# A change to a kernel

A Trainium2 kernel in Tile. Each change is traced through the code before it is run; then its result is given, and at the end why.

## The inputs

From the reference program:

~~~python
D_MODEL = 2048
BATCH = 1
SEQ = 256
DEPTH = 1
MEM_LEN = 256
BRANCH_W = D_MODEL // 2
N_BRANCH = 4
MOBA_HEADS = 8
MOBA_HEAD_DIM = BRANCH_W // MOBA_HEADS
MOBA_BLOCK = 256
MOBA_TOPK = 3
MOBA_Q_CHUNK = 16
CONV_WIDTH = 3
DSA_HEADS = 8
DSA_HEAD_DIM = BRANCH_W // DSA_HEADS
IDX_HEADS = 4
IDX_DIM = 64
DSA_TOPK_MAX = 256
DSA_Q_CHUNK = 64
MEM_HEADS = 4
MEM_HEAD_DIM = BRANCH_W // MEM_HEADS
EPS = 1e-6
SPLIT_SIZES = (BRANCH_W,) * 14 + (IDX_HEADS * IDX_DIM, IDX_DIM, IDX_HEADS) + (D_MODEL,) * N_BRANCH
IN_COLS = 14 * BRANCH_W + IDX_HEADS * IDX_DIM + IDX_DIM + IDX_HEADS + N_BRANCH * D_MODEL
kernel_name = 'hybrid_moba_conv_dsa_memory_gated'
_drawn_inputs = setup_inputs
def setup_inputs(seed: int = 0) -> dict:
    key = jax.random.key(seed)
    ks = jax.random.split(key, 11)
    f32 = jnp.float32
    x = jax.random.normal(ks[0], (BATCH, SEQ, D_MODEL), f32)
    mem = jax.random.normal(ks[1], (BATCH, MEM_LEN, D_MODEL), f32)
    ln_g = 1.0 + 0.02 * jax.random.normal(ks[2], (DEPTH, D_MODEL), f32)
    w_in = jax.random.normal(ks[3], (DEPTH, D_MODEL, IN_COLS), f32) * D_MODEL ** -0.5
    conv_w = jax.random.normal(ks[4], (DEPTH, CONV_WIDTH, BRANCH_W), f32) * CONV_WIDTH ** -0.5
    conv_b = 0.02 * jax.random.normal(ks[5], (DEPTH, BRANCH_W), f32)
    mem_ln_g = 1.0 + 0.02 * jax.random.normal(ks[6], (DEPTH, D_MODEL), f32)
    w_mem_kv = jax.random.normal(ks[7], (DEPTH, D_MODEL, 2 * BRANCH_W), f32) * D_MODEL ** -0.5
    w_branch = jax.random.normal(ks[8], (DEPTH, N_BRANCH, BRANCH_W, D_MODEL), f32) * BRANCH_W ** -0.5
    w_out = jax.random.normal(ks[9], (DEPTH, D_MODEL, D_MODEL), f32) * D_MODEL ** -0.5
    final_g = 1.0 + 0.02 * jax.random.normal(ks[10], (D_MODEL,), f32)
    return {'x': x, 'mem': mem, 'ln_g': ln_g, 'w_in': w_in, 'conv_w': conv_w, 'conv_b': conv_b,
            'mem_ln_g': mem_ln_g, 'w_mem_kv': w_mem_kv, 'w_branch': w_branch, 'w_out': w_out,
            'final_g': final_g}
def setup_inputs(seed=0):
    import zlib
    import numpy as np
    out = dict(_drawn_inputs(seed))
    spreads = {}
    factors = {'ln_g': 3.618, 'conv_b': 34.32, 'mem_ln_g': 24.45, 'final_g': 8.206}
    for name, (base, spread) in spreads.items():
        noise = np.random.default_rng([zlib.crc32(name.encode()), seed]).standard_normal(out[name].shape)
        drawn = base * np.exp(spread * noise) if base else spread * noise
        out[name] = __import__('jax').numpy.asarray(drawn.astype(out[name].dtype))
    for name, factor in factors.items():
        out[name] = (out[name] * factor).astype(out[name].dtype)
    return out
~~~

## The kernel

This version passes the check below.

~~~python
from contextlib import ExitStack
import concourse.bass as bass
import concourse.tile as tile
from concourse import mybir
from concourse.masks import make_identity
from concourse._compat import with_exitstack
F32 = mybir.dt.float32
F32R = mybir.dt.float32r
AF = mybir.ActivationFunctionType
ALU = mybir.AluOpType
AX = mybir.AxisListType
P = 128
T = 256
D = 2048
W = 1024
KC = D // P
NB = 512
EPS = 1e-6
NEG = -1e30
TAKEN = -3e38
A_Q, A_K, A_V, A_G = 0, W, 2 * W, 3 * W
C_B, C_C, C_H, C_G = 4 * W, 5 * W, 6 * W, 7 * W
S_Q, S_K, S_V, S_G = 8 * W, 9 * W, 10 * W, 11 * W
M_Q, M_G = 12 * W, 13 * W
I_ALL = 14 * W
N_IDX = 324
R_0 = 14 * W + N_IDX
BR_A, BR_C, BR_S, BR_M = 0, 1, 2, 3
TOPK = 64
@with_exitstack
def hybrid_kernel(ctx, tc, x, xT, mem, memT, ln_g, mem_ln_g, w_in, conv_w, conv_b, w_mem_kv,
                  w_branch, w_out, final_g, out):
    nc = tc.nc
    PS = bass.MemoryType.PSUM
    const = ctx.enter_context(tc.tile_pool(name="const", bufs=1))
    big = ctx.enter_context(tc.tile_pool(name="big", bufs=1))
    rawp = ctx.enter_context(tc.tile_pool(name="rawp", bufs=3))
    spl = ctx.enter_context(tc.tile_pool(name="spl", bufs=4))
    tmp = ctx.enter_context(tc.tile_pool(name="tmp", bufs=2))
    ps_acc = ctx.enter_context(tc.tile_pool(name="ps_acc", bufs=2, space=PS))
    ps_s = ctx.enter_context(tc.tile_pool(name="ps_s", bufs=2, space=PS))
    ps_1 = ctx.enter_context(tc.tile_pool(name="ps_1", bufs=1, space=PS))
    g_x = const.tile([P, KC], F32, name="g_x")
    g_m = const.tile([P, KC], F32, name="g_m")
    cw = const.tile([P, 3, 8], F32, name="cw")
    cb = const.tile([P, 8], F32, name="cb")
    nc.scalar.dma_start(out=g_x, in_=ln_g)
    nc.gpsimd.dma_start(out=g_m, in_=mem_ln_g)
    nc.gpsimd.dma_start(out=cw, in_=conv_w)
    nc.gpsimd.dma_start(out=cb, in_=conv_b)
    ident = const.tile([P, P], F32, name="ident")
    make_identity(nc, ident)
    mhalf = const.tile([P, 2], F32, name="mhalf")
    nc.gpsimd.memset(mhalf, -0.5)
    mask_a = const.tile([P, 384], F32, name="mask_a")
    nc.gpsimd.memset(mask_a, 0.0)
    nc.gpsimd.affine_select(out=mask_a[:, 0:128], in_=mask_a[:, 0:128], compare_op=ALU.is_ge,
                            fill=NEG, base=0, pattern=[[-1, 128]], channel_multiplier=1)
    nc.gpsimd.affine_select(out=mask_a[:, 128:384], in_=mask_a[:, 128:384], compare_op=ALU.is_ge,
                            fill=NEG, base=128, pattern=[[-1, 256]], channel_multiplier=1)
    def split_weights(src, nk, c, fine=False):
        raw = rawp.tile([P, 4, NB], F32, name="raw", tag="raw")[:, :nk, :c]
        v = src.rearrange("(k p) c -> p k c", p=P)
        step = 1 if fine else nk
        for k in range(0, nk, step):
            nc.sync.dma_start(out=raw[:, k:k + step], in_=v[:, k:k + step])
        parts = []
        for k0 in range(0, nk, 2):
            hi = spl.tile([P, 2, NB], F32R, name="hi", tag="hi")[:, :, :c]
            lo = spl.tile([P, 2, NB], F32R, name="lo", tag="lo")[:, :, :c]
            s = 1 if fine else 2
            for k in range(0, 2, s):
                nc.scalar.copy(out=hi[:, k:k + s], in_=raw[:, k0 + k:k0 + k + s])
                nc.vector.tensor_sub(out=lo[:, k:k + s], in0=raw[:, k0 + k:k0 + k + s],
                                     in1=hi[:, k:k + s].bitcast(F32))
            parts += [(hi[:, k], lo[:, k], k0 + k) for k in range(2)]
        return parts
    def split_tokens(src, g, hi, lo, k0, nk, fine=False):
        raw = rawp.tile([P, 4, NB], F32, name="raw", tag="raw")[:, :nk, :T]
        v = src[k0 * P:(k0 + nk) * P].rearrange("(k p) t -> p k t", p=P)
        step = 1 if fine else nk
        for k in range(0, nk, step):
            nc.sync.dma_start(out=raw[:, k:k + step], in_=v[:, k:k + step])
        for k in range(nk):
            gs = g[:, k0 + k:k0 + k + 1]
            nc.scalar.activation(out=hi[:, k0 + k], in_=raw[:, k], func=AF.Copy, scale=gs)
            nc.vector.scalar_tensor_tensor(out=lo[:, k0 + k], in0=raw[:, k], scalar=gs,
                                           in1=hi[:, k0 + k].bitcast(F32),
                                           op0=ALU.mult, op1=ALU.subtract)
    def split(hi, lo, src):
        nc.scalar.copy(out=hi, in_=src)
        nc.vector.tensor_sub(out=lo, in0=src, in1=hi.bitcast(F32))
    def project_t(src, ah, al, c, nk=KC, hook=None):
        acc = ps_acc.tile([P, 4, T], F32, name="acc", tag="acc")
        for q in range(nk // 4):
            if hook is not None:
                hook(q)
            for hi, lo, k in split_weights(src[q * 512:(q + 1) * 512], 4, c, hook is not None and q == 0):
                k += q * 4
                last = k == nk - 1
                for j, c0 in enumerate(range(0, c, P)):
                    c1 = min(c0 + P, c)
                    o = acc[:c1 - c0, j, :]
                    nc.tensor.matmul(o, lhsT=hi[:, c0:c1], rhs=ah[:, k], start=(k == 0 and j % 2 == 0),
                                     stop=False, skip_group_check=True)
                    nc.tensor.matmul(o, lhsT=hi[:, c0:c1], rhs=al[:, k], start=False,
                                     stop=False, skip_group_check=True)
                    nc.tensor.matmul(o, lhsT=lo[:, c0:c1], rhs=ah[:, k], start=False,
                                     stop=last, skip_group_check=True)
        return acc
    def project(src, ah, al, nk=KC):
        acc = ps_acc.tile([P, 2, NB], F32, name="acc", tag="acc")
        for q in range(nk // 4):
            for hi, lo, k in split_weights(src[q * 512:(q + 1) * 512], 4, NB):
                k += q * 4
                for t in range(2):
                    ts = slice(t * P, (t + 1) * P)
                    nc.tensor.matmul(acc[:, t], lhsT=ah[:, k, ts], rhs=hi, start=(k == 0), stop=False)
                    nc.tensor.matmul(acc[:, t], lhsT=ah[:, k, ts], rhs=lo, start=False, stop=False)
                    nc.tensor.matmul(acc[:, t], lhsT=al[:, k, ts], rhs=hi, start=False, stop=(k == nk - 1))
        return acc
    def inv_rms(src, name):
        ss = const.tile([P, 2], F32, name=name + "_ss")
        for t in range(2):
            raw = rawp.tile([P, D], F32, name="raw", tag="raw")
            nc.sync.dma_start(out=raw, in_=src[t * P:(t + 1) * P])
            nc.scalar.activation(out=raw, in_=raw, func=AF.Square, accum_out=ss[:, t:t + 1])
        col = const.tile([P, 2], F32, name=name + "_col")
        nc.vector.tensor_scalar(ss, ss, 1.0 / D, EPS, op0=ALU.mult, op1=ALU.add)
        nc.gpsimd.tensor_tensor(out=col, in0=ss, in1=mhalf, op=ALU.pow)
        row = const.tile([P, T], F32, name=name + "_row")
        pr = ps_s.tile([P, T], F32, name="pr", tag="s")
        for t in range(2):
            nc.tensor.transpose(pr[:, t * P:(t + 1) * P], col[:, t:t + 1].to_broadcast([P, P]), ident)
        nc.vector.tensor_copy(out=row, in_=pr)
        return col, row
    def rows(r, n):
        return r.unsqueeze(1).to_broadcast([P, n, T])
    x_h = big.tile([P, KC, T], F32R, name="x_h", tag="xh")
    x_l = big.tile([P, KC, T], F32R, name="x_l", tag="xl")
    def w_cols(c0, c=NB):
        return w_in[:, c0:c0 + c]
    stats = {}
    def to_heads(name, c0, hook=None, src=None, ah=None, al=None, row="x"):
        dst = big.tile([P, 8, T], F32, name=name, tag=name)
        for b in range(2):
            s = w_cols(c0 + b * NB) if src is None else src[:, c0 + b * NB:c0 + (b + 1) * NB]
            acc = project_t(s, x_h if ah is None else ah, x_l if al is None else al, NB,
                            hook=hook if b == 0 else None)
            if row not in stats:
                stats[row] = inv_rms(x, "x")
            nc.vector.tensor_mul(dst[:, 4 * b:4 * b + 4], acc, rows(stats[row][1], 4))
        return dst
    def to_gate(c0):
        dst = to_heads("gt", c0)
        for b in range(2):
            s = dst[:, 4 * b:4 * b + 4]
            nc.scalar.activation(out=s, in_=s, func=AF.Silu)
        return dst
    def to_values(c0, src=None, ah=None, al=None, row="x"):
        dst = big.tile([P, 2, W], F32, name="vv", tag="vv")
        for b in range(2):
            s = w_cols(c0 + b * NB) if src is None else src[:, c0 + b * NB:c0 + (b + 1) * NB]
            acc = project(s, x_h if ah is None else ah, x_l if al is None else al)
            for t in range(2):
                nc.vector.tensor_scalar(dst[:, t, b * NB:(b + 1) * NB], acc[:, t],
                                        stats[row][0][:, t:t + 1], None, op0=ALU.mult)
        return dst
    def gate_y(yp, gt, y_h, y_l, c):
        yt = tmp.tile([P, 2, T], F32, name="yt")
        nc.vector.tensor_mul(yt, yp, gt[:, c:c + 2])
        split(y_h[:, c:c + 2], y_l[:, c:c + 2], yt)
    def y_parts():
        return (big.tile([P, 8, T], F32R, name="y_h", tag="yh"),
                big.tile([P, 8, T], F32R, name="y_l", tag="yl"))
    def masked_attention(q, k, v, gt, mask):
        y_h, y_l = y_parts()
        scale = P ** -0.5
        yp = None
        for h in range(8):
            s = ps_s.tile([P, 384], F32, name="s", tag="s")
            nc.tensor.matmul(s[:, 0:128], lhsT=q[:, h, 0:128], rhs=k[:, h, 0:128], start=True, stop=True)
            nc.tensor.matmul(s[:, 128:384], lhsT=q[:, h, 128:256], rhs=k[:, h, :], start=True, stop=True)
            sm = tmp.tile([P, 384], F32, name="sm")
            nc.vector.scalar_tensor_tensor(out=sm, in0=s, scalar=scale, in1=mask, op0=ALU.mult, op1=ALU.add)
            st = tmp.tile([P, 3, 2], F32, name="st")
            pr = tmp.tile([P, 512], F32, name="pr")[:, :384]
            for t, cs in ((0, slice(0, 128)), (1, slice(128, 384))):
                nc.vector.tensor_reduce(out=st[:, 0, t:t + 1], in_=sm[:, cs], axis=AX.X, op=ALU.max, negate=True)
                nc.scalar.activation(out=pr[:, cs], in_=sm[:, cs], func=AF.Exp, bias=st[:, 0, t:t + 1],
                                     accum_out=st[:, 1, t:t + 1])
            nc.vector.reciprocal(st[:, 2], st[:, 1])
            for t, cs in ((0, slice(0, 128)), (1, slice(128, 384))):
                nc.vector.tensor_scalar(pr[:, cs], pr[:, cs], st[:, 2, t:t + 1], None, op0=ALU.mult)
            pp = ps_1.tile([P, 512], F32, name="pp", tag="pp")[:, :384]
            for i in range(3):
                nc.tensor.transpose(pp[:, i * P:(i + 1) * P], pr[:, i * P:(i + 1) * P], ident)
            pt = tmp.tile([P, 512], F32, name="pt")[:, :384]
            nc.scalar.copy(out=pt, in_=pp)
            if h % 2 == 0:
                yp = ps_1.tile([P, 2, T], F32, name="yp", tag="yp")
            hs = slice(h * P, (h + 1) * P)
            nc.tensor.matmul(yp[:, h % 2, :], lhsT=v[:, 0, hs], rhs=pt[:, 0:256], start=True, stop=False,
                             skip_group_check=True)
            nc.tensor.matmul(yp[:, h % 2, 128:256], lhsT=v[:, 1, hs], rhs=pt[:, 256:384], start=False,
                             stop=True, skip_group_check=True)
            if h % 2 == 1:
                gate_y(yp, gt, y_h, y_l, h - 1)
        return y_h, y_l
    def memory_attention(q, k, v, gt):
        y_h, y_l = y_parts()
        scale = 256 ** -0.5
        for h in range(4):
            s = ps_s.tile([P, 2, T], F32, name="s", tag="s")
            for t in range(2):
                for c in range(2):
                    nc.tensor.matmul(s[:, t], lhsT=q[:, 2 * h + c, t * P:(t + 1) * P], rhs=k[:, 2 * h + c],
                                     start=(c == 0), stop=(c == 1))
            st = tmp.tile([P, 3, 2], F32, name="st")
            nc.vector.tensor_reduce(out=st[:, 2], in_=s, axis=AX.X, op=ALU.max, negate=True)
            nc.vector.tensor_scalar(st[:, 0], st[:, 2], scale, None, op0=ALU.mult)
            pr = tmp.tile([P, 512], F32, name="pr").rearrange("p (t m) -> p t m", t=2)
            for t in range(2):
                nc.scalar.activation(out=pr[:, t], in_=s[:, t], func=AF.Exp, bias=st[:, 0, t:t + 1],
                                     scale=scale, accum_out=st[:, 1, t:t + 1])
            nc.vector.reciprocal(st[:, 2], st[:, 1])
            for t in range(2):
                nc.vector.tensor_scalar(pr[:, t], pr[:, t], st[:, 2, t:t + 1], None, op0=ALU.mult)
            pp = ps_1.tile([P, 512], F32, name="pp", tag="pp").rearrange("p (m t) -> p m t", m=2)
            for t in range(2):
                for m in range(2):
                    nc.tensor.transpose(pp[:, m, t * P:(t + 1) * P], pr[:, t, m * P:(m + 1) * P], ident)
            pt = tmp.tile([P, 512], F32, name="pt").rearrange("p (m t) -> p m t", m=2)
            nc.scalar.copy(out=pt, in_=pp)
            yp = ps_1.tile([P, 2, T], F32, name="yp", tag="yp")
            for c in range(2):
                c0 = h * 256 + c * P
                for m in range(2):
                    nc.tensor.matmul(yp[:, c], lhsT=v[:, m, c0:c0 + P], rhs=pt[:, m], start=(m == 0),
                                     stop=(m == 1))
            gate_y(yp, gt, y_h, y_l, 2 * h)
        return y_h, y_l
    def indexer():
        acc = project_t(w_cols(I_ALL, N_IDX), x_h, x_l, N_IDX)
        row = stats["x"][1]
        iq = const.tile([P, 2, T], F32, name="iq")
        nc.vector.tensor_mul(iq, acc[:, 0:2], rows(row, 2))
        ikw = const.tile([68, T], F32, name="ikw")
        nc.vector.tensor_mul(ikw, acc[0:68, 2], row[0:68])
        ikp = const.tile([P, 2, T], F32, name="ikp")
        nc.gpsimd.memset(ikp, 0.0)
        nc.gpsimd.dma_start(out=ikp[0:64, 0], in_=ikw[0:64])
        nc.gpsimd.dma_start(out=ikp[64:128, 1], in_=ikw[0:64])
        wp = ps_1.tile([P, 512], F32, name="pp", tag="pp")
        for t in range(2):
            nc.tensor.transpose(wp[:, t * 68:(t + 1) * 68], ikw[:, t * P:(t + 1) * P], ident[0:68, 0:68])
        wi = const.tile([P, 2, 4], F32, name="wi")
        for t in range(2):
            nc.vector.tensor_scalar(wi[:, t], wp[:, t * 68 + 64:t * 68 + 68], 64 ** -0.5 * 4 ** -0.5, None,
                                    op0=ALU.mult)
        mask = const.tile([P, 384], F32, name="mask_s")
        score = const.tile([P, 384], F32, name="score")
        m8 = const.tile([P, 8], F32, name="m8")
        for j in range(4):
            lg = ps_s.tile([P, 384], F32, name="s", tag="s")
            nc.tensor.matmul(lg[:, 0:128], lhsT=iq[:, j // 2, 0:128], rhs=ikp[:, j % 2, 0:128], start=True, stop=True)
            nc.tensor.matmul(lg[:, 128:384], lhsT=iq[:, j // 2, 128:256], rhs=ikp[:, j % 2], start=True, stop=True)
            rl = tmp.tile([P, 384], F32, name="sm")
            nc.scalar.activation(out=rl, in_=lg, func=AF.Relu)
            for t, cs in ((0, slice(0, 128)), (1, slice(128, 384))):
                w = wi[:, t, j:j + 1]
                if j == 0:
                    nc.vector.tensor_scalar(score[:, cs], rl[:, cs], w, 0.0, op0=ALU.mult, op1=ALU.add)
                else:
                    nc.vector.scalar_tensor_tensor(out=score[:, cs], in0=rl[:, cs], scalar=w, in1=score[:, cs],
                                                   op0=ALU.mult, op1=ALU.add)
        nc.vector.tensor_add(score, score, mask_a)
        for cs in (slice(0, 128), slice(128, 384)):
            for _ in range(TOPK // 8):
                nc.vector.max(out=m8, in_=score[:, cs])
                nc.vector.match_replace(out=score[:, cs], in_to_replace=m8, in_values=score[:, cs], imm_value=TAKEN)
        nc.vector.tensor_scalar(mask, score, -2e38, NEG, op0=ALU.is_gt, op1=ALU.mult)
        nc.vector.tensor_tensor(out=mask, in0=mask, in1=mask_a, op=ALU.min)
        return mask
    state = {"merged": None}
    def gates(b):
        sig = big.tile([P, 4, 2, NB], F32, name="sig", tag="m16b")
        for j in range(4):
            acc = project(w_cols(R_0 + b * D + j * NB), x_h, x_l)
            for t in range(2):
                nc.scalar.activation(out=sig[:, j, t], in_=acc[:, t], func=AF.Sigmoid,
                                     scale=stats["x"][0][:, t:t + 1])
        return sig
    def merge(b, sig, y_h, y_l, after=None):
        first = state["merged"] is None
        if first:
            state["merged"] = big.tile([P, 2, D], F32, name="merged", tag="m16a")
        merged = state["merged"]
        for j in range(4):
            acc = project(w_branch[b][:, j * NB:(j + 1) * NB], y_h, y_l, nk=8)
            dst = merged[:, :, j * NB:(j + 1) * NB]
            if first:
                nc.vector.tensor_mul(dst, acc, sig[:, j])
            else:
                nc.vector.tensor_mul(sig[:, j], acc, sig[:, j])
                nc.vector.tensor_add(dst, dst, sig[:, j])
            if after is not None:
                after(j)
    def load_x(q):
        split_tokens(xT, g_x, x_h, x_l, 4 * q, 4, fine=(q == 0))
    q = to_heads("qt", M_Q, hook=load_x)
    gt = to_gate(M_G)
    m_h = big.tile([P, KC, T], F32R, name="m_h", tag="m16a")
    m_l = big.tile([P, KC, T], F32R, name="m_l", tag="m16b")
    for qq in range(4):
        split_tokens(memT, g_m, m_h, m_l, 4 * qq, 4)
    stats["m"] = inv_rms(mem, "m")
    k = to_heads("kt", 0, src=w_mem_kv, ah=m_h, al=m_l, row="m")
    v = to_values(W, src=w_mem_kv, ah=m_h, al=m_l, row="m")
    y = memory_attention(q, k, v, gt)
    sig = gates(BR_M)
    merge(BR_M, sig, *y)
    mask_s = indexer()
    q = to_heads("qt", S_Q)
    k = to_heads("kt", S_K)
    v = to_values(S_V)
    gt = to_gate(S_G)
    y = masked_attention(q, k, v, gt, mask_s)
    sig = gates(BR_S)
    merge(BR_S, sig, *y)
    q = to_heads("qt", A_Q)
    k = to_heads("kt", A_K)
    v = to_values(A_V)
    gt = to_gate(A_G)
    y = masked_attention(q, k, v, gt, mask_a)
    sig = gates(BR_A)
    merge(BR_A, sig, *y)
    row = stats["x"][1]
    cc = to_heads("qt", C_C)
    u = big.tile([P, 8, T + 2], F32, name="u", tag="kt")
    nc.gpsimd.memset(u[:, :, 0:2], 0.0)
    for b in range(2):
        acc = project_t(w_cols(C_H + b * NB), x_h, x_l, NB)
        us, cs = u[:, 4 * b:4 * b + 4, 2:], cc[:, 4 * b:4 * b + 4]
        nc.vector.tensor_mul(cs, cs, rows(row, 4))
        nc.vector.tensor_mul(us, acc, cs)
    for c in range(8):
        o = cc[:, c]
        nc.vector.tensor_scalar(o, u[:, c, 2:], cw[:, 2, c:c + 1], cb[:, c:c + 1], op0=ALU.mult, op1=ALU.add)
        for i in (1, 0):
            nc.vector.scalar_tensor_tensor(out=o, in0=u[:, c, i:i + T], scalar=cw[:, i, c:c + 1], in1=o,
                                           op0=ALU.mult, op1=ALU.add)
    bt = to_heads("vv", C_B)
    for b in range(2):
        s = slice(4 * b, 4 * b + 4)
        nc.vector.tensor_mul(bt[:, s], bt[:, s], cc[:, s])
    gt = to_gate(C_G)
    y_h, y_l = y_parts()
    for b in range(2):
        s = slice(4 * b, 4 * b + 4)
        nc.vector.tensor_mul(bt[:, s], bt[:, s], gt[:, s])
        split(y_h[:, s], y_l[:, s], bt[:, s])
    sig = gates(BR_C)
    mt_h = big.tile([P, KC, T], F32R, name="mt_h", tag="xh")
    mt_l = big.tile([P, KC, T], F32R, name="mt_l", tag="xl")
    def transposed(j):
        merged = state["merged"]
        for c in range(4 * j, 4 * j + 4, 2):
            pm = ps_s.tile([P, 2, T], F32, name="s", tag="s")
            for i in range(2):
                for t in range(2):
                    nc.tensor.transpose(pm[:, i, t * P:(t + 1) * P],
                                        merged[:, t, (c + i) * P:(c + i + 1) * P], ident)
            split(mt_h[:, c:c + 2], mt_l[:, c:c + 2], pm)
    merge(BR_C, sig, y_h, y_l, after=transposed)
    xr = [big.tile([P, D], F32, name=f"xr{t}", tag=tag) for t, tag in ((0, "qt"), (1, "kt"))]
    fg = big.tile([P, D], F32, name="fg", tag="vv")
    junk = big.tile([P, NB], F32, name="junk", tag="gt")
    for t in range(2):
        nc.gpsimd.dma_start(out=xr[t], in_=x[t * P:(t + 1) * P])
    nc.gpsimd.dma_start(out=fg, in_=final_g.partition_broadcast(P))
    ss = const.tile([P, 2, 4], F32, name="o_ss")
    for n in range(4):
        ns = slice(n * NB, (n + 1) * NB)
        acc = project(w_out[:, ns], mt_h, mt_l)
        for t in range(2):
            nc.vector.tensor_add(xr[t][:, ns], acc[:, t], xr[t][:, ns])
            nc.scalar.activation(out=junk, in_=xr[t][:, ns], func=AF.Square, accum_out=ss[:, t, n:n + 1])
            if n < 3:
                nc.gpsimd.tensor_tensor(out=xr[t][:, ns], in0=xr[t][:, ns], in1=fg[:, ns], op=ALU.mult)
            else:
                nc.vector.tensor_mul(xr[t][:, ns], xr[t][:, ns], fg[:, ns])
    tot = const.tile([P, 2], F32, name="o_tot")
    inv = const.tile([P, 2], F32, name="o_inv")
    for t in range(2):
        nc.vector.tensor_reduce(out=tot[:, t:t + 1], in_=ss[:, t], axis=AX.X, op=ALU.add)
        nc.vector.tensor_scalar(tot[:, t:t + 1], tot[:, t:t + 1], 1.0 / D, EPS, op0=ALU.mult, op1=ALU.add)
        nc.gpsimd.tensor_tensor(out=inv[:, t:t + 1], in0=tot[:, t:t + 1], in1=mhalf[:, 0:1], op=ALU.pow)
        nc.vector.tensor_scalar(xr[t][:, :W], xr[t][:, :W], inv[:, t:t + 1], None, op0=ALU.mult)
        nc.sync.dma_start(out=out[t * P:(t + 1) * P, :W], in_=xr[t][:, :W])
        nc.scalar.activation(out=xr[t][:, W:], in_=xr[t][:, W:], func=AF.Copy, scale=inv[:, t:t + 1])
        nc.scalar.dma_start(out=out[t * P:(t + 1) * P, W:], in_=xr[t][:, W:])
def kernel(x, mem, ln_g, w_in, conv_w, conv_b, mem_ln_g, w_mem_kv, w_branch, w_out, final_g):
    import numpy as np
    import concourse.bacc as bacc
    from concourse.bass_utils import run_bass_kernel_spmd
    def columns(v):
        return v.reshape(-1, P).T
    arrays = {
        "x": x[0], "xT": x[0].T, "mem": mem[0], "memT": mem[0].T,
        "ln_g": columns(ln_g[0]), "mem_ln_g": columns(mem_ln_g[0]),
        "w_in": w_in[0],
        "conv_w": conv_w[0].reshape(3, 8, P).transpose(2, 0, 1), "conv_b": columns(conv_b[0]),
        "w_mem_kv": w_mem_kv[0], "w_branch": w_branch[0], "w_out": w_out[0], "final_g": final_g,
    }
    arrays = {f"in_{n}": np.ascontiguousarray(a) for n, a in arrays.items()}
    nc = bacc.Bacc("TRN2", target_bir_lowering=False, num_devices=1)
    args = [nc.dram_tensor(n, a.shape, mybir.dt.from_np(a.dtype), kind="ExternalInput").ap()
            for n, a in arrays.items()]
    args.append(nc.dram_tensor("out_0", (T, D), F32, kind="ExternalOutput").ap())
    with tile.TileContext(nc) as tc:
        hybrid_kernel(tc, *args)
    r = run_bass_kernel_spmd(nc, [arrays], core_ids=[0])
    return r.results[0]["out_0"].reshape(x.shape)
~~~

## The check

Each version is built for the chip and then run in the instruction-level simulator with its race detector on. The run must end, and the outputs must be finite and agree with the reference within bounds. A version can fail by a data race, a semaphore race, a deadlock, NaN or inf, wrong values, a read of memory that it has not written, or a refusal by the build. The simulator fills memory that was never written with NaN and refuses most reads of bytes that still belong to an earlier tile. Tile gives a tile its slot at its first write; tiles of one tag take their slots in the order in which the code first writes them, while other ready work may be reordered; a deadlock over slots is found when the kernel is built.

## Change 1, to the kernel above

~~~diff
--- before.py
+++ after.py
@@ -44,7 +44,7 @@
     g_m = const.tile([P, KC], F32, name="g_m")
     cw = const.tile([P, 3, 8], F32, name="cw")
     cb = const.tile([P, 8], F32, name="cb")
-    nc.scalar.dma_start(out=g_x, in_=ln_g)
+    nc.gpsimd.dma_start(out=g_x, in_=ln_g)
     nc.gpsimd.dma_start(out=g_m, in_=mem_ln_g)
     nc.gpsimd.dma_start(out=cw, in_=conv_w)
     nc.gpsimd.dma_start(out=cb, in_=conv_b)
@@ -58,66 +58,69 @@
                             fill=NEG, base=0, pattern=[[-1, 128]], channel_multiplier=1)
     nc.gpsimd.affine_select(out=mask_a[:, 128:384], in_=mask_a[:, 128:384], compare_op=ALU.is_ge,
                             fill=NEG, base=128, pattern=[[-1, 256]], channel_multiplier=1)
-    def split_weights(src, nk, c, fine=False):
-        raw = rawp.tile([P, 4, NB], F32, name="raw", tag="raw")[:, :nk, :c]
-        v = src.rearrange("(k p) c -> p k c", p=P)
-        step = 1 if fine else nk
-        for k in range(0, nk, step):
-            nc.sync.dma_start(out=raw[:, k:k + step], in_=v[:, k:k + step])
-        parts = []
-        for k0 in range(0, nk, 2):
-            hi = spl.tile([P, 2, NB], F32R, name="hi", tag="hi")[:, :, :c]
-            lo = spl.tile([P, 2, NB], F32R, name="lo", tag="lo")[:, :, :c]
-            s = 1 if fine else 2
-            for k in range(0, 2, s):
-                nc.scalar.copy(out=hi[:, k:k + s], in_=raw[:, k0 + k:k0 + k + s])
-                nc.vector.tensor_sub(out=lo[:, k:k + s], in0=raw[:, k0 + k:k0 + k + s],
-                                     in1=hi[:, k:k + s].bitcast(F32))
-            parts += [(hi[:, k], lo[:, k], k0 + k) for k in range(2)]
-        return parts
-    def split_tokens(src, g, hi, lo, k0, nk, fine=False):
-        raw = rawp.tile([P, 4, NB], F32, name="raw", tag="raw")[:, :nk, :T]
-        v = src[k0 * P:(k0 + nk) * P].rearrange("(k p) t -> p k t", p=P)
-        step = 1 if fine else nk
-        for k in range(0, nk, step):
-            nc.sync.dma_start(out=raw[:, k:k + step], in_=v[:, k:k + step])
-        for k in range(nk):
-            gs = g[:, k0 + k:k0 + k + 1]
-            nc.scalar.activation(out=hi[:, k0 + k], in_=raw[:, k], func=AF.Copy, scale=gs)
-            nc.vector.scalar_tensor_tensor(out=lo[:, k0 + k], in0=raw[:, k], scalar=gs,
-                                           in1=hi[:, k0 + k].bitcast(F32),
-                                           op0=ALU.mult, op1=ALU.subtract)
     def split(hi, lo, src):
         nc.scalar.copy(out=hi, in_=src)
         nc.vector.tensor_sub(out=lo, in0=src, in1=hi.bitcast(F32))
-    def project_t(src, ah, al, c, nk=KC, hook=None):
-        acc = ps_acc.tile([P, 4, T], F32, name="acc", tag="acc")
-        for q in range(nk // 4):
-            if hook is not None:
-                hook(q)
-            for hi, lo, k in split_weights(src[q * 512:(q + 1) * 512], 4, c, hook is not None and q == 0):
-                k += q * 4
-                last = k == nk - 1
-                for j, c0 in enumerate(range(0, c, P)):
-                    c1 = min(c0 + P, c)
-                    o = acc[:c1 - c0, j, :]
-                    nc.tensor.matmul(o, lhsT=hi[:, c0:c1], rhs=ah[:, k], start=(k == 0 and j % 2 == 0),
-                                     stop=False, skip_group_check=True)
-                    nc.tensor.matmul(o, lhsT=hi[:, c0:c1], rhs=al[:, k], start=False,
-                                     stop=False, skip_group_check=True)
-                    nc.tensor.matmul(o, lhsT=lo[:, c0:c1], rhs=ah[:, k], start=False,
-                                     stop=last, skip_group_check=True)
+    def raw_tile(c):
+        return rawp.tile([P, 4 * NB], F32, name="raw", tag="raw").rearrange("p (k c) -> p k c", c=c)
+    def rows_of(src):
+        return src.rearrange("(k p) c -> p k c", p=P)
+    def split_weights(src, c, w, fine=None):
+        v = rows_of(src)
+        nk = v.shape[1]
+        per, half = 4 * NB // w, 2 * NB // w
+        for k0 in range(0, nk, per):
+            raw = raw_tile(w)[:, :, :c]
+            if fine is None or k0 > 0:
+                nc.sync.dma_start(out=raw, in_=v[:, k0:k0 + per])
+            for h0 in range(0, per, half):
+                hi, lo = (spl.tile([P, 2 * NB], F32R, name=n, tag=n).rearrange("p (k c) -> p k c", c=w)[:, :, :c]
+                          for n in ("hi", "lo"))
+                if fine is None or k0 > 0:
+                    split(hi, lo, raw[:, h0:h0 + half])
+                for k in range(half):
+                    kk = k0 + h0 + k
+                    if fine is not None:
+                        fine(kk)
+                        if k0 == 0:
+                            nc.sync.dma_start(out=raw[:, h0 + k], in_=v[:, kk])
+                            split(hi[:, k], lo[:, k], raw[:, h0 + k])
+                    yield hi[:, k], lo[:, k], kk
+    def split_tokens(raw, k, g, dst):
+        gs = g[:, k:k + 1]
+        nc.scalar.activation(out=dst[:, 0], in_=raw, func=AF.Copy, scale=gs)
+        nc.vector.scalar_tensor_tensor(out=dst[:, 1], in0=raw, scalar=gs, in1=dst[:, 0].bitcast(F32),
+                                       op0=ALU.mult, op1=ALU.subtract)
+    def project_t(src, act, c=256, fine=None):
+        acc = ps_acc.tile([P, 2, 2, T], F32, name="acc", tag="acc")
+        nk = src.shape[0] // P
+        for hi, lo, k in split_weights(src, c, 256, fine):
+            for j, c0 in enumerate(range(0, c, P)):
+                c1 = min(c0 + P, c)
+                nc.tensor.matmul(acc[:c1 - c0, j], lhsT=hi[:, c0:c1], rhs=act(k), start=(k == 0), stop=False)
+                nc.tensor.matmul(acc[:c1 - c0, j, 1], lhsT=lo[:, c0:c1], rhs=act(k)[:, 0], start=False,
+                                 stop=(k == nk - 1))
         return acc
-    def project(src, ah, al, nk=KC):
+    def sum_t(dst, acc, n=2, rows=P):
+        low = tmp.tile([P, 2, T], F32, name="low")
+        nc.scalar.copy(out=low[:rows, :n], in_=acc[:rows, :n, 1])
+        nc.vector.tensor_add(dst, acc[:rows, :n, 0], low[:rows, :n])
+    def project(src, act, c=NB, t_outer=False):
         acc = ps_acc.tile([P, 2, NB], F32, name="acc", tag="acc")
-        for q in range(nk // 4):
-            for hi, lo, k in split_weights(src[q * 512:(q + 1) * 512], 4, NB):
-                k += q * 4
-                for t in range(2):
-                    ts = slice(t * P, (t + 1) * P)
-                    nc.tensor.matmul(acc[:, t], lhsT=ah[:, k, ts], rhs=hi, start=(k == 0), stop=False)
-                    nc.tensor.matmul(acc[:, t], lhsT=ah[:, k, ts], rhs=lo, start=False, stop=False)
-                    nc.tensor.matmul(acc[:, t], lhsT=al[:, k, ts], rhs=hi, start=False, stop=(k == nk - 1))
+        nk = src.shape[0] // P
+        parts = split_weights(src, c, c)
+        if t_outer:
+            parts = list(parts)
+            steps = ((p, t) for t in range(2) for p in parts)
+        else:
+            steps = ((p, t) for p in parts for t in range(2))
+        for (hi, lo, k), t in steps:
+            ts = slice(t * P, (t + 1) * P)
+            ah, al = act(k)[:, 0, ts], act(k)[:, 1, ts]
+            o = acc[:, t, :c]
+            nc.tensor.matmul(o, lhsT=ah, rhs=hi, start=(k == 0), stop=False)
+            nc.tensor.matmul(o, lhsT=ah, rhs=lo, start=False, stop=False)
+            nc.tensor.matmul(o, lhsT=al, rhs=hi, start=False, stop=(k == nk - 1))
         return acc
     def inv_rms(src, name):
         ss = const.tile([P, 2], F32, name=name + "_ss")
@@ -136,45 +139,43 @@
         return col, row
     def rows(r, n):
         return r.unsqueeze(1).to_broadcast([P, n, T])
-    x_h = big.tile([P, KC, T], F32R, name="x_h", tag="xh")
-    x_l = big.tile([P, KC, T], F32R, name="x_l", tag="xl")
+    x_hl = big.tile([P, KC, 2, T], F32R, name="x_hl", tag="xhl")
+    def x_act(k):
+        return x_hl[:, k]
     def w_cols(c0, c=NB):
         return w_in[:, c0:c0 + c]
-    stats = {}
-    def to_heads(name, c0, hook=None, src=None, ah=None, al=None, row="x"):
+    def to_heads(name, src, c0, act, row, hook=None):
         dst = big.tile([P, 8, T], F32, name=name, tag=name)
-        for b in range(2):
-            s = w_cols(c0 + b * NB) if src is None else src[:, c0 + b * NB:c0 + (b + 1) * NB]
-            acc = project_t(s, x_h if ah is None else ah, x_l if al is None else al, NB,
-                            hook=hook if b == 0 else None)
-            if row not in stats:
-                stats[row] = inv_rms(x, "x")
-            nc.vector.tensor_mul(dst[:, 4 * b:4 * b + 4], acc, rows(stats[row][1], 4))
+        for b in range(4):
+            acc = project_t(src[:, c0 + b * 256:c0 + (b + 1) * 256], act)
+            if hook is not None:
+                hook(b)
+            d = dst[:, 2 * b:2 * b + 2]
+            sum_t(d, acc)
+            nc.vector.tensor_mul(d, d, rows(row, 2))
         return dst
-    def to_gate(c0):
-        dst = to_heads("gt", c0)
+    def to_gate(c0, hook=None):
+        dst = to_heads("gt", w_in, c0, x_act, x_row, hook)
         for b in range(2):
             s = dst[:, 4 * b:4 * b + 4]
             nc.scalar.activation(out=s, in_=s, func=AF.Silu)
         return dst
-    def to_values(c0, src=None, ah=None, al=None, row="x"):
+    def to_values(src, c0, act, col):
         dst = big.tile([P, 2, W], F32, name="vv", tag="vv")
         for b in range(2):
-            s = w_cols(c0 + b * NB) if src is None else src[:, c0 + b * NB:c0 + (b + 1) * NB]
-            acc = project(s, x_h if ah is None else ah, x_l if al is None else al)
-            for t in range(2):
-                nc.vector.tensor_scalar(dst[:, t, b * NB:(b + 1) * NB], acc[:, t],
-                                        stats[row][0][:, t:t + 1], None, op0=ALU.mult)
+            acc = project(src[:, c0 + b * NB:c0 + (b + 1) * NB], act)
+            for t in range(2):
+                nc.vector.tensor_scalar(dst[:, t, b * NB:(b + 1) * NB], acc[:, t], col[:, t:t + 1], None,
+                                        op0=ALU.mult)
         return dst
-    def gate_y(yp, gt, y_h, y_l, c):
+    def gate_y(yp, gt, y, c):
         yt = tmp.tile([P, 2, T], F32, name="yt")
         nc.vector.tensor_mul(yt, yp, gt[:, c:c + 2])
-        split(y_h[:, c:c + 2], y_l[:, c:c + 2], yt)
+        split(y[:, c:c + 2, 0], y[:, c:c + 2, 1], yt)
     def y_parts():
-        return (big.tile([P, 8, T], F32R, name="y_h", tag="yh"),
-                big.tile([P, 8, T], F32R, name="y_l", tag="yl"))
+        return big.tile([P, 8, 2, T], F32R, name="y", tag="y")
     def masked_attention(q, k, v, gt, mask):
-        y_h, y_l = y_parts()
+        y = y_parts()
         scale = P ** -0.5
         yp = None
         for h in range(8):
@@ -205,10 +206,10 @@
             nc.tensor.matmul(yp[:, h % 2, 128:256], lhsT=v[:, 1, hs], rhs=pt[:, 256:384], start=False,
                              stop=True, skip_group_check=True)
             if h % 2 == 1:
-                gate_y(yp, gt, y_h, y_l, h - 1)
-        return y_h, y_l
+                gate_y(yp, gt, y, h - 1)
+        return y
     def memory_attention(q, k, v, gt):
-        y_h, y_l = y_parts()
+        y = y_parts()
         scale = 256 ** -0.5
         for h in range(4):
             s = ps_s.tile([P, 2, T], F32, name="s", tag="s")
@@ -238,15 +239,18 @@
                 for m in range(2):
                     nc.tensor.matmul(yp[:, c], lhsT=v[:, m, c0:c0 + P], rhs=pt[:, m], start=(m == 0),
                                      stop=(m == 1))
-            gate_y(yp, gt, y_h, y_l, 2 * h)
-        return y_h, y_l
+            gate_y(yp, gt, y, 2 * h)
+        return y
     def indexer():
-        acc = project_t(w_cols(I_ALL, N_IDX), x_h, x_l, N_IDX)
-        row = stats["x"][1]
+        acc = project_t(w_cols(I_ALL, 256), x_act)
         iq = const.tile([P, 2, T], F32, name="iq")
-        nc.vector.tensor_mul(iq, acc[:, 0:2], rows(row, 2))
-        ikw = const.tile([68, T], F32, name="ikw")
-        nc.vector.tensor_mul(ikw, acc[0:68, 2], row[0:68])
+        sum_t(iq, acc)
+        nc.vector.tensor_mul(iq, iq, rows(x_row, 2))
+        acc = project_t(w_cols(I_ALL + 256, 68), x_act, c=68)
+        ikw = const.tile([68, 1, T], F32, name="ikw")
+        sum_t(ikw, acc, n=1, rows=68)
+        ikw = ikw[:, 0]
+        nc.vector.tensor_mul(ikw, ikw, x_row[0:68])
         ikp = const.tile([P, 2, T], F32, name="ikp")
         nc.gpsimd.memset(ikp, 0.0)
         nc.gpsimd.dma_start(out=ikp[0:64, 0], in_=ikw[0:64])
@@ -286,18 +290,17 @@
     def gates(b):
         sig = big.tile([P, 4, 2, NB], F32, name="sig", tag="m16b")
         for j in range(4):
-            acc = project(w_cols(R_0 + b * D + j * NB), x_h, x_l)
-            for t in range(2):
-                nc.scalar.activation(out=sig[:, j, t], in_=acc[:, t], func=AF.Sigmoid,
-                                     scale=stats["x"][0][:, t:t + 1])
+            acc = project(w_cols(R_0 + b * D + j * NB), x_act)
+            for t in range(2):
+                nc.scalar.activation(out=sig[:, j, t], in_=acc[:, t], func=AF.Sigmoid, scale=x_col[:, t:t + 1])
         return sig
-    def merge(b, sig, y_h, y_l, after=None):
+    def merge(b, sig, y, after=None):
         first = state["merged"] is None
         if first:
             state["merged"] = big.tile([P, 2, D], F32, name="merged", tag="m16a")
         merged = state["merged"]
         for j in range(4):
-            acc = project(w_branch[b][:, j * NB:(j + 1) * NB], y_h, y_l, nk=8)
+            acc = project(w_branch[b][:, j * NB:(j + 1) * NB], lambda k: y[:, k])
             dst = merged[:, :, j * NB:(j + 1) * NB]
             if first:
                 nc.vector.tensor_mul(dst, acc, sig[:, j])
@@ -306,63 +309,83 @@
                 nc.vector.tensor_add(dst, dst, sig[:, j])
             if after is not None:
                 after(j)
-    def load_x(q):
-        split_tokens(xT, g_x, x_h, x_l, 4 * q, 4, fine=(q == 0))
-    q = to_heads("qt", M_Q, hook=load_x)
-    gt = to_gate(M_G)
-    m_h = big.tile([P, KC, T], F32R, name="m_h", tag="m16a")
-    m_l = big.tile([P, KC, T], F32R, name="m_l", tag="m16b")
-    for qq in range(4):
-        split_tokens(memT, g_m, m_h, m_l, 4 * qq, 4)
-    stats["m"] = inv_rms(mem, "m")
-    k = to_heads("kt", 0, src=w_mem_kv, ah=m_h, al=m_l, row="m")
-    v = to_values(W, src=w_mem_kv, ah=m_h, al=m_l, row="m")
+    xT_v, memT_v = rows_of(xT), rows_of(memT)
+    xraw = {}
+    def load_x(k):
+        if k % 8 == 0:
+            xraw["t"] = raw_tile(T)
+        if k < 8:
+            nc.sync.dma_start(out=xraw["t"][:, k], in_=xT_v[:, k])
+        elif k == 8:
+            nc.sync.dma_start(out=xraw["t"], in_=xT_v[:, 8:16])
+        split_tokens(xraw["t"][:, k % 8], k, g_x, x_hl[:, k])
+    q = big.tile([P, 8, T], F32, name="qt", tag="qt")
+    for b in range(4):
+        acc = project_t(w_cols(M_Q + b * 256, 256), x_act, fine=load_x if b == 0 else None)
+        sum_t(q[:, 2 * b:2 * b + 2], acc)
+    x_col, x_row = inv_rms(x, "x")
+    nc.vector.tensor_mul(q, q, rows(x_row, 8))
+    m_hl = [big.tile([P, 8, 2, T], F32R, name=n, tag=n) for n in ("m16a", "m16b")]
+    stats = {}
+    def load_mem(b):
+        if b in (0, 1):
+            raw = raw_tile(T)
+            nc.sync.dma_start(out=raw, in_=memT_v[:, 8 * b:8 * b + 8])
+            for k in range(8):
+                split_tokens(raw[:, k], 8 * b + k, g_m, m_hl[b][:, k])
+        if b == 2:
+            stats["m"] = inv_rms(mem, "m")
+    def m_act(k):
+        return m_hl[k // 8][:, k % 8]
+    gt = to_gate(M_G, load_mem)
+    m_col, m_row = stats["m"]
+    k = to_heads("kt", w_mem_kv, 0, m_act, m_row)
+    v = to_values(w_mem_kv, W, m_act, m_col)
     y = memory_attention(q, k, v, gt)
     sig = gates(BR_M)
-    merge(BR_M, sig, *y)
+    merge(BR_M, sig, y)
     mask_s = indexer()
-    q = to_heads("qt", S_Q)
-    k = to_heads("kt", S_K)
-    v = to_values(S_V)
+    q = to_heads("qt", w_in, S_Q, x_act, x_row)
+    k = to_heads("kt", w_in, S_K, x_act, x_row)
+    v = to_values(w_in, S_V, x_act, x_col)
     gt = to_gate(S_G)
     y = masked_attention(q, k, v, gt, mask_s)
     sig = gates(BR_S)
-    merge(BR_S, sig, *y)
-    q = to_heads("qt", A_Q)
-    k = to_heads("kt", A_K)
-    v = to_values(A_V)
+    merge(BR_S, sig, y)
+    q = to_heads("qt", w_in, A_Q, x_act, x_row)
+    k = to_heads("kt", w_in, A_K, x_act, x_row)
+    v = to_values(w_in, A_V, x_act, x_col)
     gt = to_gate(A_G)
     y = masked_attention(q, k, v, gt, mask_a)
     sig = gates(BR_A)
-    merge(BR_A, sig, *y)
-    row = stats["x"][1]
-    cc = to_heads("qt", C_C)
+    merge(BR_A, sig, y)
+    cc = to_heads("qt", w_in, C_C, x_act, x_row)
     u = big.tile([P, 8, T + 2], F32, name="u", tag="kt")
     nc.gpsimd.memset(u[:, :, 0:2], 0.0)
-    for b in range(2):
-        acc = project_t(w_cols(C_H + b * NB), x_h, x_l, NB)
-        us, cs = u[:, 4 * b:4 * b + 4, 2:], cc[:, 4 * b:4 * b + 4]
-        nc.vector.tensor_mul(cs, cs, rows(row, 4))
-        nc.vector.tensor_mul(us, acc, cs)
+    for b in range(4):
+        acc = project_t(w_cols(C_H + b * 256, 256), x_act)
+        us, cs = u[:, 2 * b:2 * b + 2, 2:], cc[:, 2 * b:2 * b + 2]
+        sum_t(us, acc)
+        nc.vector.tensor_mul(cs, cs, rows(x_row, 2))
+        nc.vector.tensor_mul(us, us, cs)
     for c in range(8):
         o = cc[:, c]
         nc.vector.tensor_scalar(o, u[:, c, 2:], cw[:, 2, c:c + 1], cb[:, c:c + 1], op0=ALU.mult, op1=ALU.add)
         for i in (1, 0):
             nc.vector.scalar_tensor_tensor(out=o, in0=u[:, c, i:i + T], scalar=cw[:, i, c:c + 1], in1=o,
                                            op0=ALU.mult, op1=ALU.add)
-    bt = to_heads("vv", C_B)
+    bt = to_heads("vv", w_in, C_B, x_act, x_row)
     for b in range(2):
         s = slice(4 * b, 4 * b + 4)
         nc.vector.tensor_mul(bt[:, s], bt[:, s], cc[:, s])
     gt = to_gate(C_G)
-    y_h, y_l = y_parts()
+    y = y_parts()
     for b in range(2):
         s = slice(4 * b, 4 * b + 4)
         nc.vector.tensor_mul(bt[:, s], bt[:, s], gt[:, s])
-        split(y_h[:, s], y_l[:, s], bt[:, s])
+        split(y[:, s, 0], y[:, s, 1], bt[:, s])
     sig = gates(BR_C)
-    mt_h = big.tile([P, KC, T], F32R, name="mt_h", tag="xh")
-    mt_l = big.tile([P, KC, T], F32R, name="mt_l", tag="xl")
+    mt = big.tile([P, KC, 2, T], F32R, name="mt", tag="xhl")
     def transposed(j):
         merged = state["merged"]
         for c in range(4 * j, 4 * j + 4, 2):
@@ -371,35 +394,39 @@
                 for t in range(2):
                     nc.tensor.transpose(pm[:, i, t * P:(t + 1) * P],
                                         merged[:, t, (c + i) * P:(c + i + 1) * P], ident)
-            split(mt_h[:, c:c + 2], mt_l[:, c:c + 2], pm)
-    merge(BR_C, sig, y_h, y_l, after=transposed)
+            split(mt[:, c:c + 2, 0], mt[:, c:c + 2, 1], pm)
+    merge(BR_C, sig, y, after=transposed)
     xr = [big.tile([P, D], F32, name=f"xr{t}", tag=tag) for t, tag in ((0, "qt"), (1, "kt"))]
     fg = big.tile([P, D], F32, name="fg", tag="vv")
-    junk = big.tile([P, NB], F32, name="junk", tag="gt")
+    junk = big.tile([P, 2, NB], F32, name="junk", tag="gt")
     for t in range(2):
         nc.gpsimd.dma_start(out=xr[t], in_=x[t * P:(t + 1) * P])
     nc.gpsimd.dma_start(out=fg, in_=final_g.partition_broadcast(P))
-    ss = const.tile([P, 2, 4], F32, name="o_ss")
-    for n in range(4):
-        ns = slice(n * NB, (n + 1) * NB)
-        acc = project(w_out[:, ns], mt_h, mt_l)
+    blocks = [(0, NB), (NB, NB), (2 * NB, NB), (3 * NB, 256), (3 * NB + 256, 256)]
+    last = len(blocks) - 1
+    ss = const.tile([P, 2, last + 1], F32, name="o_ss")
+    pre = const.tile([P, 2], F32, name="o_pre")
+    var = const.tile([P, 2], F32, name="o_var")
+    inv = const.tile([P, 2], F32, name="o_inv")
+    for n, (c0, c) in enumerate(blocks):
+        ns = slice(c0, c0 + c)
+        acc = project(w_out[:, ns], lambda k: mt[:, k], c, t_outer=(n == last))
         for t in range(2):
-            nc.vector.tensor_add(xr[t][:, ns], acc[:, t], xr[t][:, ns])
-            nc.scalar.activation(out=junk, in_=xr[t][:, ns], func=AF.Square, accum_out=ss[:, t, n:n + 1])
-            if n < 3:
-                nc.gpsimd.tensor_tensor(out=xr[t][:, ns], in0=xr[t][:, ns], in1=fg[:, ns], op=ALU.mult)
-            else:
-                nc.vector.tensor_mul(xr[t][:, ns], xr[t][:, ns], fg[:, ns])
-    tot = const.tile([P, 2], F32, name="o_tot")
-    inv = const.tile([P, 2], F32, name="o_inv")
-    for t in range(2):
-        nc.vector.tensor_reduce(out=tot[:, t:t + 1], in_=ss[:, t], axis=AX.X, op=ALU.add)
-        nc.vector.tensor_scalar(tot[:, t:t + 1], tot[:, t:t + 1], 1.0 / D, EPS, op0=ALU.mult, op1=ALU.add)
-        nc.gpsimd.tensor_tensor(out=inv[:, t:t + 1], in0=tot[:, t:t + 1], in1=mhalf[:, 0:1], op=ALU.pow)
-        nc.vector.tensor_scalar(xr[t][:, :W], xr[t][:, :W], inv[:, t:t + 1], None, op0=ALU.mult)
-        nc.sync.dma_start(out=out[t * P:(t + 1) * P, :W], in_=xr[t][:, :W])
-        nc.scalar.activation(out=xr[t][:, W:], in_=xr[t][:, W:], func=AF.Copy, scale=inv[:, t:t + 1])
-        nc.scalar.dma_start(out=out[t * P:(t + 1) * P, W:], in_=xr[t][:, W:])
+            o = xr[t][:, ns]
+            nc.vector.tensor_add(o, acc[:, t, :c], o)
+            nc.scalar.activation(out=junk[:, t, :c], in_=o, func=AF.Square, accum_out=ss[:, t, n:n + 1])
+            nc.vector.tensor_mul(o, o, fg[:, ns])
+            if n == last - 1:
+                nc.vector.tensor_reduce(out=pre[:, t:t + 1], in_=ss[:, t, :last], axis=AX.X, op=ALU.add)
+                nc.vector.tensor_scalar(pre[:, t:t + 1], pre[:, t:t + 1], 1.0 / D, EPS, op0=ALU.mult, op1=ALU.add)
+            if n == last:
+                nc.vector.tensor_scalar(var[:, t:t + 1], ss[:, t, n:], 1.0 / D, pre[:, t:t + 1], op0=ALU.mult,
+                                        op1=ALU.add)
+                nc.gpsimd.tensor_tensor(out=inv[:, t:t + 1], in0=var[:, t:t + 1], in1=mhalf[:, 0:1], op=ALU.pow)
+                nc.vector.tensor_scalar(xr[t][:, :W], xr[t][:, :W], inv[:, t:t + 1], None, op0=ALU.mult)
+                nc.sync.dma_start(out=out[t * P:(t + 1) * P, :W], in_=xr[t][:, :W])
+                nc.scalar.activation(out=xr[t][:, W:], in_=xr[t][:, W:], func=AF.Copy, scale=inv[:, t:t + 1])
+                nc.scalar.dma_start(out=out[t * P:(t + 1) * P, W:], in_=xr[t][:, W:])
 def kernel(x, mem, ln_g, w_in, conv_w, conv_b, mem_ln_g, w_mem_kv, w_branch, w_out, final_g):
     import numpy as np
     import concourse.bacc as bacc
~~~

### Trace

1. Hunks in order.
 - `g_x` load moves to the gpsimd queue.
 - `split_weights` becomes a generator over tag `raw` (3 slots, 8 KiB) and tags `hi`/`lo` (4 slots each, 4 KiB); `split_tokens` handles one k.
 - `project_t` uses `acc` [P,2,2,T]; `sum_t` adds tmp tile `low`; `project` gains `c` and `t_outer`.
 - `x_h`/`x_l` merge into `x_hl` (tag `xhl`), `y_h`/`y_l` into `y`, `mt_h`/`mt_l` into `mt`, and `m_h`/`m_l` into `m_hl` on m16a/m16b.
 - `to_heads` runs four blocks of 256 columns; the indexer is split into 256 + 68 columns.
 - Token loading becomes `load_x(k)` and `load_mem(b)`.
 - The tail has five blocks with `pre`, `var`, `inv`, and `junk` [P,2,NB].

2. `g_x`. Same bytes and dtype on another queue. `split_tokens` reads the tile `g_x`, so Tile places the wait. Closed.

3. Generator geometry. With w=256, per=8 and half=4; raw is [P,8,256] and hi/lo are [P,4,256]. With w=512, per=4 and half=2. nk is 16 for `w_in`, `w_mem_kv` and `w_out`, and 8 for `w_branch`; each is a multiple of per. For c=68 the slice `[:, :, :c]` limits the DMA, split and lhsT alike, so no unwritten column is read.

4. The fine path, first trips. At k0=0 no whole load is issued. At kk=0 `fine(0)` takes an x raw tile, loads `xT_v[:, 0]` and writes `x_hl[:, 0]`; then the weight slice is loaded and split; then the yield. So `act(0)` has a writer before its matmul. Middle trip kk=8: the weight tile is loaded whole and split, `fine(8)` takes a new x tile, loads 8:16 and splits slice 0. Last trip kk=15 reads slice 7 of that whole load. All 16 k are written before use.

5. Could the raw slots lock? First writes run x0, w0, w1, x1. The fourth needs x0's slot, whose readers are the splits for k=0..7, all emitted earlier and needing only their own DMAs and `g_x`. hi/lo need two tiles each per raw tile, with four slots, and matmuls free them in order. No cycle.

6. PSUM of `project_t`. `acc` is 2·2·256·4 = 4096 bytes, two banks. `acc[:, j]` is 512 fp32, exactly one bank, and the rhs `x_hl[:, k]` is [P,2,256], 512 columns, at the moving limit. At k=0 `start` clears bank j and sets all 512 columns, leaving hi·ah and hi·al. The `lo` matmul has start=False and adds lo·ah to the second half, whose bits are set. The Trainium skill's page on PSUM says a matmul without `first_mm` adds where the bit is set, so the three products survive. Bank j=1 gets its own start.

7. Is the dropped `skip_group_check=True` a fault? The old code carried an exemption, and there odd j began without start. Now each bank has one start, at k=0, and one stop, at k=nk-1, though the stop lands only on the half `acc[..., j, 1]`. No second group opens in that bank before it. The kernel's own `yp` matmuls stop on a partial range with the exemption kept. The checker's code is not printed, so whether it objects to a partial stop is not decided here; the start and stop count per bank is balanced.

8. `sum_t`. ScalarE copies `acc[..., 1]` into `low`, and VectorE adds `acc[..., 0]` and `low`: one PSUM input only. The add needs `low`, so the two PSUM reads are ordered. For the 68-row case, `acc[:68, :1]` and `low[:68, :1]` read only rows 0..67 of bank 0, which were written. `ikw[:, 0]` is then [68,T], as its later readers expect.

9. Values. `q` is summed raw and then multiplied by `rows(x_row, 8)` after `inv_rms`; `to_heads` scales each block. In the conv branch `cs` gets the second row factor and `us` = H·cs, as before. Index columns 0..255 are the queries and 256..323 the keys and weights, matching 64+4. `gates` and `to_values` use `x_col`/`m_col`, assigned before their calls.

10. Hooks of `to_gate(M_G, load_mem)`. b=0 and b=1 fill `m_hl[0]` and `m_hl[1]`, eight k each; b=2 sets `stats["m"]`, read after `to_gate` returns. `m_act(k)` covers 0..15. `sig` takes m16b and `merged` m16a only after the memory projections were emitted, so their releases come first.

11. `mt` takes `xhl` at its first write, in `transposed(0)`. The last reads of `x_hl` are in `gates(BR_C)`, emitted earlier. Order is safe.

12. `t_outer`. `list(parts)` emits all splits first: 16/4 = 4 hi and 4 lo tiles held together. There are exactly four slots per tag, and the tiles of block 3 are freed by its own matmuls. Four fit.

13. Tail arithmetic. Blocks end at 512, 1024, 1536, 1792, 2048. At n=3 `pre` reduces `ss[:, t, :4]`, all four written, adding EPS once. At n=4 `var` = ss4/D + pre, an fp32 immediate and an fp32 pointer. Every column is multiplied by `fg` before the scale by `inv`; in-place hazards are on tracked tiles. `junk` is 4 KiB in the 8 KiB `gt` slot, whose readers ended before `gates(BR_C)`.

14. Space in bytes per partition: big 114752, rawp 24576, spl 32768, tmp 19520 with `low`, const about 12928: 204544. Against about 208 KiB (212992), roughly 8 KiB remain. PSUM stays at 4+2+2 = 8 banks.

15. Weighing. No line gives a wrong value, an unwritten read, or a slot cycle. The riskiest new access is the half-bank `lo` matmul into `acc[..., j, 1]`, closed by `start=(k == 0)` over the full bank just before it. The residual doubt is the unprinted group check of step 7. The version is expected to pass.

Verdict before the run: it passes the check (chance of passing: 82 in 100).

### Result

The version passed the check.

## Why change 1 passed

A near version read memory that it had not written, or went out of bounds:

~~~text
RuntimeError: Attempt to read data for psum tensor acc_10478 (id: 164) accessed memory that's potentially conflicting with
  - acc_10208 (line 109, id: 162)
~~~

From that version to this one:

~~~diff
--- before.py
+++ after.py
@@ -110,13 +110,16 @@
         nk = src.shape[0] // P
         parts = split_weights(src, c, c)
-        for todo in ([(p, t) for p in list(parts)] for t in range(2)) if t_outer else \
-                    ([(p, t) for t in range(2)] for p in parts):
-            for (hi, lo, k), t in todo:
-                ts = slice(t * P, (t + 1) * P)
-                ah, al = act(k)[:, 0, ts], act(k)[:, 1, ts]
-                o = acc[:, t, :c]
-                nc.tensor.matmul(o, lhsT=ah, rhs=hi, start=(k == 0), stop=False)
-                nc.tensor.matmul(o, lhsT=ah, rhs=lo, start=False, stop=False)
-                nc.tensor.matmul(o, lhsT=al, rhs=hi, start=False, stop=(k == nk - 1))
+        if t_outer:
+            parts = list(parts)
+            steps = ((p, t) for t in range(2) for p in parts)
+        else:
+            steps = ((p, t) for p in parts for t in range(2))
+        for (hi, lo, k), t in steps:
+            ts = slice(t * P, (t + 1) * P)
+            ah, al = act(k)[:, 0, ts], act(k)[:, 1, ts]
+            o = acc[:, t, :c]
+            nc.tensor.matmul(o, lhsT=ah, rhs=hi, start=(k == 0), stop=False)
+            nc.tensor.matmul(o, lhsT=ah, rhs=lo, start=False, stop=False)
+            nc.tensor.matmul(o, lhsT=al, rhs=hi, start=False, stop=(k == nk - 1))
         return acc
     def inv_rms(src, name):
~~~

The place most easily broken is the last output block, the only one for which `t_outer=(n == last)` is true. `split_weights` is now a generator, so it can be walked once, while `t_outer` walks the parts twice. `parts = list(parts)` runs once, before `steps = ((p, t) for t in range(2) for p in parts)`, so t=0 and t=1 each meet all 16 parts and both banks of `acc` are written.

The near version put `list(parts)` inside the per-t expression. At t=0 it drained the generator; at t=1 it returned an empty list. No matmul then wrote `acc[:, 1, :256]`, yet the tail reads `acc[:, t, :c]` for t=1. The slot's second bank still belonged to an older tile, which fits the message: reading `acc_10478` met `acc_10208`. The message names the tiles but not the reading instruction; the read is likely `nc.vector.tensor_add(o, acc[:, t, :c], o)` at t=1. The deciding rule is Python's single-use generator, from the code, with the checker's refusal of bytes of an earlier tile.

Holding the list is affordable: 16 parts at four per tile are four `hi` and four `lo` tiles, and each tag has four slots.

On a chip. No chip run of this version is shown, and a pass in the simulator leaves that open.

The trace in hindsight. The forecast was right. Step 12 came nearest: it saw that `list(parts)` emits all splits first and counted four tiles against four slots. It did not ask whether t=1 still receives parts from a single-use generator, which is the fault of the near version; step 15 named the half-bank `lo` matmul as the riskiest access instead. The byte total 204544, the eight banks and the order x0, w0, w1, x1 recount correctly. Step 7 rested on the unprinted group check; the pass settles that this checker accepts a stop on half of the bank with `skip_group_check=True` dropped.

To carry over. When a function that returned a list becomes a generator, check every caller that walks its result more than once, and that the list is made once, outside the repeated loop.
